# A change to a kernel

A Trainium2 kernel in raw Bass. Each change is traced through the code before it is run; then its result is given, and at the end why.

## The inputs

From the reference program:

~~~python
D_MODEL = 1024
BATCH = 1
SEQ = 512
DEPTH = 1
N_META = 16
BLOCK_Q = 128
A_HEADS = 8
A_HEAD_DIM = 64
A_WIDTH = A_HEADS * A_HEAD_DIM
IDX_HEADS = 8
IDX_DIM = 64
TOPK_MAX = 256
B_HEADS = 8
B_NOPE = 64
B_ROPE = 32
B_V = 64
B_WIDTH = B_HEADS * B_V
Q_LORA = 256
KV_LORA = 128
ROPE_THETA = 10000.0
REL_BUCKETS = 32
REL_MAX_DIST = 128
D_MIX = A_WIDTH + B_WIDTH
IN_SPLITS = (
    A_WIDTH,
    A_WIDTH,
    A_WIDTH,
    A_WIDTH,
    IDX_HEADS * IDX_DIM,
    IDX_DIM,
    IDX_HEADS,
    Q_LORA,
    KV_LORA,
    B_ROPE,
    B_WIDTH,
)
D_IN = sum(IN_SPLITS)
IN_OFFSETS = tuple(int(v) for v in np.cumsum(IN_SPLITS)[:-1])
ALPHA = (2.0 * DEPTH) ** 0.25
BETA = (8.0 * DEPTH) ** -0.25
LN_EPS = 1e-5
RMS_EPS = 1e-6
NEG = float(np.finfo(np.float32).min)
kernel_name = "hymba_dsa_mla_deepnorm"
_drawn_inputs = setup_inputs
def setup_inputs(seed: int = 0) -> dict:
    key = jax.random.key(seed)
    ks = jax.random.split(key, 16)
    f32 = jnp.float32
    nrm = lambda k, shape: jax.random.normal(k, shape, dtype=f32)
    return {
        "x": nrm(ks[0], (BATCH, SEQ, D_MODEL)),
        "meta_tokens": nrm(ks[1], (N_META, D_MODEL)),
        "ln_emb_g": 1.0 + 0.02 * nrm(ks[2], (D_MODEL,)),
        "ln_emb_b": 0.02 * nrm(ks[3], (D_MODEL,)),
        "w_in": nrm(ks[4], (DEPTH, D_MODEL, D_IN)) * D_MODEL ** -0.5,
        "w_uq": nrm(ks[5], (DEPTH, Q_LORA, B_HEADS * (B_NOPE + B_ROPE))) * Q_LORA ** -0.5,
        "q_norm_g": 1.0 + 0.02 * nrm(ks[6], (DEPTH, Q_LORA)),
        "w_ukv": nrm(ks[7], (DEPTH, KV_LORA, B_HEADS * (B_NOPE + B_V))) * KV_LORA ** -0.5,
        "kv_norm_g": 1.0 + 0.02 * nrm(ks[8], (DEPTH, KV_LORA)),
        "rel_bias": 0.2 * nrm(ks[9], (REL_BUCKETS, A_HEADS)),
        "w_out": nrm(ks[10], (DEPTH, D_MIX, D_MODEL)) * (D_MIX ** -0.5) * BETA,
        "ln_post_g": 1.0 + 0.02 * nrm(ks[11], (DEPTH, D_MODEL)),
        "ln_post_b": 0.02 * nrm(ks[12], (DEPTH, D_MODEL)),
    }
def setup_inputs(seed=0):
    import zlib
    import numpy as np
    out = dict(_drawn_inputs(seed))
    spreads = {}
    factors = {'ln_emb_g': 2.732,
     'ln_emb_b': 2.824,
     'q_norm_g': 8.0,
     'kv_norm_g': 8.0,
     'rel_bias': 8.0,
     'ln_post_g': 2.829,
     'ln_post_b': 2.887}
    for name, (base, spread) in spreads.items():
        noise = np.random.default_rng([zlib.crc32(name.encode()), seed]).standard_normal(out[name].shape)
        drawn = base * np.exp(spread * noise) if base else spread * noise
        out[name] = __import__('jax').numpy.asarray(drawn.astype(out[name].dtype))
    for name, factor in factors.items():
        out[name] = (out[name] * factor).astype(out[name].dtype)
    return out
~~~

## The kernel

This version passes the check below. Parts that the changes do not touch are left out, as marked.

~~~python
import math
from contextlib import ExitStack
import concourse.bass as bass
import concourse.mybir as mybir
import numpy as np
F32 = mybir.dt.float32
F32R = mybir.dt.float32r
BF16 = mybir.dt.bfloat16
ALU = mybir.AluOpType
ACT = mybir.ActivationFunctionType
AX_X = mybir.AxisListType.X
P = 128
D = 1024
DC = D // P
META = 16
NQ = 512
T = META + NQ
QT = NQ // P
TILES = [(4, META), (0, P), (1, P), (2, P), (3, P)]
CUT = (512, 512, 512, 320)
HIGH_BY_DVE = (2, 4, 6)
HEADS = 8
HD = 64
PAIRS = HEADS // 2
ROPE = 32
QL = 256
KVL = 128
TOPK = 128
PICKED = TOPK - META
ROUNDS = PICKED // 8
BUCKETS = 32
ALPHA = 2.0 ** 0.25
LN_EPS = 1e-5
RMS_EPS = 1e-6
SCALE_A = HD ** -0.5
SCALE_B = (HD + ROPE) ** -0.5
SCALE_W = HEADS ** -0.5
MASKED = -float(2.0 ** 100)
FUTURE = -1e38
TAKEN = -3.4e38
QA, KA, VA, GA, QI, KI, WI, CQ, CKV, KPE, GB = 0, 512, 1024, 1536, 2048, 2560, 2624, 2632, 2888, 3016, 3048
CHUNKS = [(128 * j, min(128, T - 128 * j)) for j in range(5)]
NK = [META + 128 * (i + 1) for i in range(QT)]
POFF = [0, 144, 416, 816]
PW = 1344
SOFF = [800, 0, 1024, 272]
UNITS = [[3, 1, 0], [2]]
CO = [0, 512, 912, 1184, 1328]
IOFF = [896, 1024, 512, 0]
IW = 1280
VECW = 656
RING = 4
RAW = 3
BLOCKS = ([("cq", 0), ("cq", 1), ("ckv", 0), ("kpe", 0), ("ki", 0)] + [("qi", p) for p in range(PAIRS)]
          + [("gate", c) for c in range(DC)] + [("uqpe", 0), ("uv", 0), ("uqk", 1)])
BLOCKS += [("va", 0), ("va", 1), ("va", 2), ("va", 3), ("uqk", 3)]
for _p in range(PAIRS):
    BLOCKS += [("qa", _p), ("ka", _p)]
BLOCKS += [("out", g) for g in range(8)]
WIDE = {("cq", 0), ("ckv", 0), ("va", 0), ("va", 2)}
EXTRA = [("out", 4), ("out", 5)]
NB = {b: n for n, b in enumerate(BLOCKS)}
UP = [(("uv", 0), 4), (("uqk", 1), 0), (("uqk", 1), 3), (("uqk", 3), 0)]
SLOT, PREV = [], []
_pos, _owner = 0, {}
for _b in BLOCKS:
    if _b in WIDE and _pos % 2:
        _pos += 1
    if _b in EXTRA:
        SLOT.append(RING + EXTRA.index(_b))
        PREV.append(None)
        continue
    SLOT.append(_pos % RING)
    PREV.append(_owner.get(_pos % RING))
    _owner[_pos % RING] = len(SLOT) - 1
    _pos += 1
LOW_BY_DVE = [b in (("out", 0), ("out", 2), ("out", 4)) for b in BLOCKS]
def last_reader(b):
    kind, n = BLOCKS[b]
    return {"cq": ("cq", 0, 4), "ckv": ("ckv", 0, 4), "kpe": ("ckv", 0, 4), "ki": ("ki", 0, 1),
            "uqpe": ("qpe", 1, 1), "uv": ("kn", 0, 1), "uqk": ("kn", 2 if n == 1 else 3, 1), "va": ("va", n // 2, 4),
            "ka": ("ka", n, 1), "out": ("out", n, 3)}.get(kind, (kind, n, 0))
def schedule():
    order, loaded = [], [0]
    def need(block, extra=0):
        while loaded[0] < len(BLOCKS) and (loaded[0] <= NB[block] or extra):
            prev = PREV[loaded[0]]
            if (prev is not None and ("J",) + last_reader(prev) not in order
                    or BLOCKS[loaded[0]] in EXTRA and ("S", 2 * HEADS - 1) not in order):
                assert loaded[0] > NB[block], (block, BLOCKS[prev])
                break
            extra -= loaded[0] > NB[block]
            order.append(("W", loaded[0]))
            loaded[0] += 1
    def job(kind, n=0, m=0, extra=1):
        block = {"cq": ("cq", 1), "ckv": ("kpe", 0), "ki": ("ki", 0), "qpe": ("uqpe", 0), "uv": ("uv", 0),
                 "qn": UP[n % PAIRS][0], "kn": UP[n % PAIRS][0], "va": ("va", 2 * n + 1)}.get(kind, (kind, n))
        need(block)
        order.append(("J", kind, n, m))
        need(block, extra)
    for t in range(5):
        job("cq", 0, t)
    for t in range(5):
        job("ckv", 0, t)
        if t in (1, 4):
            order.append(("RES", t // 4))
    order.append(("RMS",))
    job("ki", 0, 0)
    job("ki", 0, 1)
    job("qi", 0)
    order.append(("RES", 2))
    job("qi", 1)
    order.append(("RES", 3))
    order.append(("LOW", 0))
    job("gate", 0)
    order.append(("LOW", 1))
    rounds = list(range(ROUNDS))
    for h in range(HEADS):
        order.append(("I", h))
        if h in (2, 4):
            job("gate", h // 2)
        if h in (1, 3):
            job("qi", h // 2 + 2)
    for c in range(3, DC):
        job("gate", c)
        order.append(("TOPK", rounds.pop(0)))
        if c in (3, 5):
            order.append(("TOPK", rounds.pop(0)))
    for g in range(2):
        job("qpe", g, 0)
        job("qpe", g, 1)
    order.append(("TOPK", rounds.pop(0)))
    for t in range(5):
        job("uv", 0, t)
    order.append(("ZERO",))
    job("qn", 0)
    job("kn", 0, 0)
    job("kn", 0, 1)
    va = [(g, t) for g in range(2) for t in range(5)]
    outs = [(g, t) for g in range(4) for t in range(QT)]
    for g in range(2 * HEADS):
        p = (g % HEADS) // 2
        more = p + 1 < PAIRS
        if g < HEADS:
            jobs = [("va", *va.pop(0)) for _ in range((2, 1, 1, 1, 2, 1, 2, 0)[g])]
            if g % 2 and more:
                jobs = [("qn", p + 1)] + jobs + [("kn", p + 1, 0), ("kn", p + 1, 1)]
            if g == HEADS - 1:
                jobs = [("qa", 0), ("ka", 0, 0), ("ka", 0, 1)]
        elif more:
            jobs = [("ka", p + 1, 0), ("ka", p + 1, 1)] if g % 2 else [("qa", p + 1)]
        else:
            jobs = [("out", *outs.pop(0)) for _ in range(6)]
        order += [("S", g), ("X", g)]
        values = [("PV", g - 2)] if g >= 2 else []
        if g < HEADS - 1:
            order += [("R", g)]
            if g == 0:
                order.append(("TOPK", rounds.pop(0)))
            if jobs[0][0] == "qn":
                job(*jobs.pop(0), extra=0)
            order += values
            between = jobs[-2:] if g % 2 and more else jobs[-1:]
            jobs = jobs[:-len(between)]
        elif not more:
            order += values
            job(*jobs.pop(0), extra=0)
            order += [("R", g)]
        else:
            order += [("R", g)]
        if g == HEADS - 1:
            order.append(("BIAS",))
        if g >= HEADS - 1:
            between = [] if more else [jobs.pop(), ]
        for j in jobs:
            job(*j, extra=int(j[0] == "out"))
        if g:
            order.append(("TP", g - 1))
        if HEADS - 1 <= g and more:
            order += values
        for j in between:
            job(*j, extra=int(j[0] == "out"))
        if g:
            order.append(("TQ", g - 1))
        need(BLOCKS[0], 2)
        if g < HEADS and rounds:
            order.append(("TOPK", rounds.pop(0)))
        if g == HEADS - 3:
            assert not rounds
            order.append(("MASK",))
        if g == 2 * HEADS - 3:
            order += [("MIX", c) for c in (4, 5, 6, 7)]
        if g == 2 * HEADS - 2:
            order += [("MIX", 0), ("MIX", 1)]
    order += [("TP", 2 * HEADS - 1), ("PV", 2 * HEADS - 2), ("TQ", 2 * HEADS - 1), ("MIX", 2)]
    while outs:
        job("out", *outs.pop(0))
    order.append(("PV", 2 * HEADS - 1))
    need(("out", 5))
    order += [("EARLY", 0), ("EARLY", 1), ("MIX", 3)]
    for t in range(QT):
        job("out", 4, t)
        job("out", 5, t)
        order.append(("LNA", t))
        if t:
            order.append(("LNC", t - 1))
        job("out", 6, t)
        job("out", 7, t)
        order.append(("LNB", t))
    order.append(("LNC", QT - 1))
    return order
ORDER = schedule()
JOBS = [s[1:] for s in ORDER if s[0] == "J"]
NJ = {j: n for n, j in enumerate(JOBS)}
EMPTY = {"cq": (1, 0), "ckv": (1, 0), "ki": (2, 2), "qi": (2, 2), "gate": (1, 0), "qpe": (0, 1), "uv": (1, 0),
         "qn": (1, 1), "kn": (1, 1), "va": (1, 0), "qa": (2, 2), "ka": (4, 4), "out": (0, 1)}
BY_ACT, BY_DVE = [0], [0]
for _j in JOBS:
    BY_ACT.append(BY_ACT[-1] + EMPTY[_j[0]][0])
    BY_DVE.append(BY_DVE[-1] + EMPTY[_j[0]][1])
BLOCK_OF = {"cq": lambda n, m: [("cq", 0), ("cq", 1)], "ckv": lambda n, m: [("ckv", 0), ("kpe", 0)],
            "ki": lambda n, m: [("ki", 0)], "qpe": lambda n, m: [("uqpe", 0)], "uv": lambda n, m: [("uv", 0)],
            "qn": lambda n, m: [UP[n][0]], "kn": lambda n, m: [UP[n][0]],
            "va": lambda n, m: [("va", 2 * n), ("va", 2 * n + 1)]}
MIXED = [s[1] for s in ORDER if s[0] == "MIX"]
LAST_JOB = [NJ[last_reader(_b)] for _b in range(len(BLOCKS))]
LAST_IN_JOB = max(n for n, j in enumerate(JOBS) if j[0] != "out")
TOPK_OPS = 2 * QT
def build(nc, x, meta, ln_emb_g, ln_emb_b, rel_bias, ln_post_g, ln_post_b, weights, gains, onehot, cos_t,
          sin_t, out):
    bias_dram = nc.dram_tensor("bias_by_distance", (HEADS, P, VECW), F32, kind="Internal").ap()
    ctx = ExitStack()
    with ctx:
        def sb(name, shape, dt=F32, into=None):
            return (into or ctx).enter_context(nc.sbuf_tensor(name, shape, dt))
        def sem(name):
            return ctx.enter_context(nc.semaphore(name))
        res = sb("res", [P, QT, D])
        hh = sb("hh", [P, DC, T], F32R)
        hl = sb("hl", [P, DC, T], F32R)
        raw = sb("raw", [P, RAW, DC, P])
        wh = sb("wh", [P, DC, RING * P], F32R)
        wl = sb("wl", [P, DC, RING * P], F32R)
        pr = sb("pr", [P, 2, PW])
        pt = sb("pt", [P, 2, PW])
        mix = sb("mix", [P, DC, NQ])
        v_b = sb("v_b", [P, 5, HEADS * HD])
        qs = sb("qs", [P, 2, 2, NQ], F32R)
        iw = sb("iw", [P, IW])
        mask = sb("mask", [P, PW], BF16)
        ident = sb("ident", [P, P])
        identb = sb("identb", [P, P], BF16)
        causal = sb("causal", [P, 144], BF16)
        tmp = sb("tmp", [P, 2, NQ])
        wi = sb("wi", [P, QT, HEADS])
        top8 = sb("top8", [P, QT, 8])
        st = sb("st", [P, 5, 2, 6])
        mv = sb("mv", [P, 5, 2])
        rstd = sb("rstd", [P, 5])
        nmr = sb("nmr", [P, 5])
        sq = sb("sq", [P, 2, 5])
        rq = sb("rq", [P, 2, 5])
        mx = sb("mx", [P, 2, 4])
        nm = sb("nm", [P, 2, 4])
        den = sb("den", [P, 2, 4])
        rden = sb("rden", [P, 2, 4])
        gain = sb("gain", [P, 2 * DC + 3])
        gcol, bcol = gain[:, 0:DC], gain[:, DC:2 * DC]
        qg, kvg = gain[:, 2 * DC:2 * DC + 2], gain[:, 2 * DC + 2:2 * DC + 3]
        rb = sb("rb", [BUCKETS, HEADS])
        wit = sb("wit", [HEADS, NQ])
        eps_ln = sb("eps_ln", [P, 1])
        eps_rms = sb("eps_rms", [P, 1])
        with ExitStack() as latent:
            k_b = sb("k_b", [96, 2, T], into=latent)
            q_b = sb("q_b", [96, 2, NQ], into=latent)
            cqh = sb("cqh", [P, 2, NQ], F32R, latent)
            cql = sb("cql", [P, 2, NQ], F32R, latent)
            ckh = sb("ckh", [P, T], F32R, latent)
            ckl = sb("ckl", [P, T], F32R, latent)
            qpe = sb("qpe", [P, 2, NQ], into=latent)
            cos_sb = sb("cos_sb", [P, T], into=latent)
            sin_sb = sb("sin_sb", [P, T], into=latent)
        with ExitStack() as output:
            wxh = sb("wxh", [P, DC, 2 * P], F32R, output)
            wxl = sb("wxl", [P, DC, 2 * P], F32R, output)
        sparse = ctx.enter_context(ExitStack())
        bias = sb("bias", [P, HEADS, T], into=sparse)
        ks = sb("ks", [P, 2, 2, T], F32R, sparse)
        pad = sb("pad", [P, 1152], into=sparse)
        with ExitStack() as index:
            ki = sb("ki", [P, 2, T], F32R, index)
            ci = sb("ci", [P, NQ], into=index)
        v_a = sb("v_a", [P, 5, HEADS * HD])
        low = pr[:, :, :].rearrange("p b n -> p (b n)")[:, 0:5 * 456].rearrange("p (t n) -> p t n", t=5)
        x_meta = pt[0:META, 1, 0:D]
        emb_g, emb_b = pt[:, 0, 0:D], pt[:, 1, 0:D]
        post_g, post_b = pr[:, 0, 0:D], pr[:, 1, 0:D]
        oh_sb = iw[0:BUCKETS, 0:VECW]
        vec_sb = mix[0:HEADS, 0:2, :].rearrange("p a n -> p (a n)")[:, 0:VECW]
        ps_s = ctx.enter_context(nc.psum_tensor("ps_s", [P, 1536], F32))
        ps_t = ctx.enter_context(nc.psum_tensor("ps_t", [P, 1024], F32))
        ps_o = ctx.enter_context(nc.psum_tensor("ps_o", [P, 512], F32))
        ps_j = ctx.enter_context(nc.psum_tensor("ps_j", [P, 2, 512], F32))
        x_in = [sem(f"x_in{t}") for t in range(5)]
        par_in = sem("par_in")
        emb_in = sem("emb_in")
        tab_in = sem("tab_in")
        oh_in = sem("oh_in")
        raw_in = [sem(f"raw_in{s}") for s in range(RAW)]
        vec_out = sem("vec_out")
        bias_in = [sem(f"bias_in{h}") for h in range(HEADS)]
        qpe_in = sem("qpe_in")
        post_in = sem("post_in")
        y_out = sem("y_out")
        made = sem("made")
        w_low = sem("w_low")
        w_low_dve = sem("w_low_dve")
        w_high = sem("w_high")
        scaled = sem("scaled")
        res_done = sem("res_done")
        zeroed = sem("zeroed")
        stats = sem("stats")
        root = sem("root")
        xn_done = sem("xn_done")
        x_t = sem("x_t")
        h_aff = sem("h_aff")
        h_high = sem("h_high")
        h_high_act = sem("h_high_act")
        shift = sem("shift")
        ln_pool = sem("ln_pool")
        y_pool = sem("y_pool")
        h_low = sem("h_low")
        meta_s = sem("meta_s")
        vec_mm = sem("vec_mm")
        vec_cp = sem("vec_cp")
        job_mm = sem("job_mm")
        job_act = sem("job_act")
        job_dve = sem("job_dve")
        rope_t = sem("rope_t")
        ssq = sem("ssq")
        low_t = sem("low_t")
        low_act = sem("low_act")
        low_dve = sem("low_dve")
        wi_mm = sem("wi_mm")
        wi_cp = sem("wi_cp")
        i_mm = sem("i_mm")
        i_relu = sem("i_relu")
        i_add = sem("i_add")
        topk = sem("topk")
        masked = sem("masked")
        s_mm = sem("s_mm")
        s_max = sem("s_max")
        s_neg = sem("s_neg")
        e_done = sem("e_done")
        r_done = sem("r_done")
        t_mm = sem("t_mm")
        t_act = sem("t_act")
        t_dve = sem("t_dve")
        o_mm = sem("o_mm")
        o_mix = sem("o_mix")
        mix_h = sem("mix_h")
        mix_l = sem("mix_l")
        ln_s = sem("ln_s")
        y_done = sem("y_done")
        bn_s = sem("bn_s")
        eps = sem("eps")
        kp = sem("kp")
        def hbank(c):
            return (ps_s[:, 512:1024], ps_o[:, :], ps_t[:, 512:1024], ps_j[:, 1, :])[c % 4]
        def lbank(k):
            return (ps_s if k % 2 == 0 else ps_t)[:, 0:T]
        def cells(buf, b):
            kind = BLOCKS[b][0]
            rows = {"uv": 7, "uqk": 6 if BLOCKS[b][1] == 1 else 3}.get(kind, DC)
            cols = {"kpe": 72, "ki": HD}.get(kind, P)
            return buf[:, 0:rows, 0:cols]
        def raw_of(b):
            return cells(raw[:, b % RAW, :, :], b)
        def ring_of(high, b):
            buf, slot = (wh if high else wl), SLOT[b]
            if slot >= RING:
                buf, slot = (wxh if high else wxl), slot - RING
            return cells(buf[:, :, slot * P:slot * P + P], b)
        def low_made(eng, b):
            eng.wait_ge(w_low, LOW_BY_DVE[:b + 1].count(False))
            if any(LOW_BY_DVE[:b + 1]):
                eng.wait_ge(w_low_dve, LOW_BY_DVE[:b + 1].count(True))
        def slot_free(eng, b):
            if PREV[b] is not None:
                eng.wait_ge(job_mm, LAST_JOB[PREV[b]] + 1)
            if SLOT[b] >= RING:
                eng.wait_ge(s_neg, 4 * HEADS)
        def low_part(eng, b, done):
            eng.wait_ge(w_high, b + 1)
            slot_free(eng, b)
            eng.tensor_tensor(ring_of(False, b), raw_of(b), ring_of(True, b).bitcast(F32),
                              ALU.subtract).then_inc(done, 1)
        def high_part(act, b):
            act.wait_ge(raw_in[b % RAW], 16 * (b // RAW + 1))
            slot_free(act, b)
            act.activation(ring_of(True, b), raw_of(b), ACT.Copy).then_inc(w_high, 1)
        def q_free(act, kind, n):
            if kind == "qi" and n >= 2:
                act.wait_ge(i_mm, 3 * (2 * n - 2))
            if kind == "qa":
                act.wait_ge(i_mm, 3 * HEADS)
                if n >= 2:
                    act.wait_ge(s_mm, 2 * (HEADS + 2 * n - 2))
        def k_free(act, n):
            if n:
                act.wait_ge(s_mm, 2 * (HEADS + 2 * n))
            else:
                act.wait_ge(s_mm, 2 * HEADS)
                act.wait_ge(job_mm, NJ["kn", PAIRS - 1, 1] + 1)
                act.wait_ge(rope_t, 2)
                act.wait_ge(low_dve, 5)
                act.wait_ge(qpe_in, 32 * PAIRS)
        block = ctx.enter_context(nc.Block())
        @block.sync
        def _(sp):
# ... lines 422 to 426 left out
            sp.dma_start(oh_sb, onehot).then_inc(oh_in, 16)
            for b in range(len(BLOCKS)):
                if b >= RAW:
                    low_made(sp, b - RAW)
# ... lines 431 to 450 left out
        def _(pool):
# ... lines 452 to 465 left out
            for stage, *arg in ORDER:
                if stage == "W":
                    if not LOW_BY_DVE[arg[0]]:
                        low_part(pool, arg[0], w_low)
                elif stage == "RES":
# ... lines 471 to 497 left out
        def _(act):
            def spread_bias(h):
                src = bass.AP(bias_dram.tensor, h * P * VECW, [[VECW - 1, P], [1, T]])
                act.dma_start(bias[:, h, :], src).then_inc(bias_in[h], 16)
# ... lines 502 to 514 left out
            for c in range(DC):
# ... lines 516 to 518 left out
                act.activation(tmp[:, c % 2, :], hbank(c), ACT.Identity, bias=bcol[:, c:c + 1],
                               scale=gcol[:, c:c + 1]).then_inc(h_aff, 1)
                if c not in HIGH_BY_DVE:
                    act.wait_ge(h_aff, c + 1)
                    act.activation(hh[:, c, META:T], tmp[:, c % 2, :], ACT.Copy).then_inc(h_high_act, 1)
# ... lines 524 to 530 left out
            for stage, *arg in ORDER:
# ... lines 532 to 534 left out
                elif stage == "J":
# ... lines 536 to 559 left out
                    elif kind == "uv":
                        r = CHUNKS[m][1]
                        act.activation(v_b[0:r, m, :], bank[0:r, :], ACT.Copy).then_inc(job_act, 1)
                    elif kind == "qn":
                        act.wait_ge(rope_t, n // 2 + 1)
                        if n:
# ... lines 566 to 569 left out
                        act.activation(q_b[0:HD, 0, :], bank[0:HD, :], ACT.Copy).then_inc(job_act, 1)
                    elif kind == "kn":
                        if n:
                            act.wait_ge(s_mm, 4 * n)
                        act.activation(k_b[0:HD, 0, 264 * m:264 * m + 264], bank[0:HD, 0:264],
                                       ACT.Copy).then_inc(job_act, 1)
                    elif kind == "va":
                        r = CHUNKS[m][1]
                        if n == 0 and m == 0:
                            act.wait_ge(i_mm, 3 * HEADS)
                            act.wait_ge(i_add, 4)
# ... lines 581 to 588 left out
                elif stage == "BIAS":
                    act.wait_ge(vec_out, 16)
                    act.wait_ge(s_mm, 2 * HEADS)
                    act.wait_ge(job_mm, NJ["kn", PAIRS - 1, 1] + 1)
                    act.wait_ge(rope_t, 2)
                    act.wait_ge(low_dve, 5)
# ... lines 595 to 615 left out
                elif stage == "I":
                    h = arg[0]
                    for u in range(3):
                        act.wait_ge(i_mm, 3 * h + u + 1)
                        if h >= 2:
                            act.wait_ge(i_add, 4 * (h - 1))
                        elif h == 0 and u == 0:
                            act.wait_ge(low_t, 4)
                        w = (512, 512, 256)[u]
                        act.activation(pr[:, h % 2, 512 * u:512 * u + w], ps_s[:, 512 * u:512 * u + w],
                                       ACT.Relu).then_inc(i_relu, 1)
                elif stage == "X":
# ... lines 628 to 631 left out
                    for n, i in enumerate(UNITS[0] + UNITS[1]):
                        act.wait_ge(s_neg, 2 * g + (1 if n < 3 else 2))
                        if n == 0 and 2 <= g <= HEADS:
                            act.wait_ge(t_mm, 3 * (g - 1))
                        if n == 0 and g >= 2:
                            act.wait_ge(r_done, 2 * (g - 1))
                        if n == 0 and g < 2:
                            act.wait_ge(i_add, 4 * HEADS)
                        dst = pr[:, k, POFF[i]:POFF[i] + NK[i]]
# ... lines 641 to 673 left out
        def _(dve):
# ... lines 675 to 706 left out
            for c in range(DC):
                if c in HIGH_BY_DVE:
                    dve.wait_ge(h_aff, c + 1)
                    dve.tensor_copy(hh[:, c, META:T], tmp[:, c % 2, :]).then_inc(h_high, 1)
                    dve.wait_ge(h_high, len([d for d in HIGH_BY_DVE if d <= c]))
                else:
                    dve.wait_ge(h_high_act, c + 1 - len([d for d in HIGH_BY_DVE if d <= c]))
                dve.tensor_tensor(hl[:, c, META:T], tmp[:, c % 2, :], hh[:, c, META:T].bitcast(F32),
                                  ALU.subtract).then_inc(h_low, 1)
            for stage, *arg in ORDER:
# ... lines 717 to 719 left out
                elif stage == "J":
# ... lines 721 to 725 left out
                    if kind in ("cq", "ckv"):
                        r, k, w = CHUNKS[m][1], int(kind == "ckv"), (KVL if kind == "ckv" else QL)
                        a = low[0:r, m, QL * k:QL * k + w]
                        dve.wait_ge(job_act, BY_ACT[j + 1])
                        if kind == "cq" and m == 0:
                            dve.wait_ge(made, 6)
                        if k or m:
                            dve.wait_ge(ssq, 5 * k + m)
                        dve.tensor_tensor_reduce(tmp[0:r, 1, 0:w], a, a, 1.0, 0.0, ALU.mult, ALU.add,
# ... lines 735 to 748 left out
                    elif kind == "qpe":
                        tab = sin_sb if m else cos_sb
                        dve.wait_ge(tab_in, 32)
                        if n and not m:
                            dve.wait_ge(rope_t, n)
                        dve.tensor_tensor(tmp[:, m, :], bank, tab[:, META:T], ALU.mult).then_inc(job_dve, 1)
                        if m:
                            dve.wait_ge(job_dve, BY_DVE[j + 1])
                            dve.tensor_tensor(qpe[:, n, :], tmp[:, 0, :], tmp[:, 1, :], ALU.add).then_inc(rope_t, 1)
                    elif kind == "qn":
                        if n:
                            dve.wait_ge(s_mm, 4 * n)
                        dve.tensor_copy(q_b[0:HD, 1, :], bank[HD:P, :]).then_inc(job_dve, 1)
                    elif kind == "kn":
                        if n:
                            dve.wait_ge(s_mm, 4 * n)
# ... lines 765 to 883 left out
                elif stage == "TP":
# ... lines 885 to 895 left out
                    last.then_inc(t_dve, 1)
                elif stage == "PV" and arg[0] % 2:
                    g = arg[0]
                    c = (g // 2 + 4) % 8
# ... lines 900 to 931 left out
        def _(pe):
# ... lines 933 to 952 left out
            def passes(dst, weights, states, rows, flip=False, ready=None, part=(True, True)):
                (wa, wb), (ha, hb) = weights, states
                n, count = 0, 3 * len(rows)
                for r in rows:
                    if ready:
                        ready(r)
                    for w, h in ((wa, ha), (wa, hb), (wb, ha)):
                        a, b = (h(r), w(r)) if flip else (w(r), h(r))
                        last = pe.matmul(dst, a, b, start=n == 0 and part[0], stop=n == count - 1 and part[1])
                        n += 1
                return last
            def both(high, low_, f):
                return (lambda r: f(high, r)), (lambda r: f(low_, r))
            def output_part(n, m, start, end):
                high, low_, s = wh, wl, SLOT[NB["out", n]] * P
                if s >= RING * P:
                    high, low_, s = wxh, wxl, s - RING * P
                base = 4 if n < 4 else 0
                def ready(i):
                    pe.wait_ge(mix_h, MIXED.index(base + i) + 1)
                    pe.wait_ge(mix_l, MIXED.index(base + i) + 1)
                dst = ps_j[:, NJ["out", n, m] % 2, 0:256].rearrange("p (a n) -> p a n", a=2)
                return passes(dst, both(high, low_, lambda x, i: x[:, 2 * i:2 * i + 2, s:s + P]),
                              both(hh, hl, lambda x, i: x[:, base + i, m * P:m * P + P]), range(start, end),
                              flip=True, ready=ready if n in (0, 4, 5) and m == 0 else None, part=(start == 0, end == 4))
            for stage, *arg in ORDER:
                if stage == "EARLY":
# ... lines 980 to 986 left out
                elif stage == "J":
# ... lines 988 to 999 left out
                    if kind in ("cq", "ckv", "va", "out"):
                        w = {"cq": QL, "ckv": 200, "va": 256, "out": 256}[kind]
                        if kind == "out":
                            early = n in (4, 5) and m == 0
                            last = output_part(n, m, 3 if early else 0, 4)
                        else:
# ... lines 1006 to 1012 left out
                    elif kind in ("ki", "ka"):
                        r = HD if kind == "ki" else P
                        last = passes(bank[0:r, 0:264], both(wh, wl, lambda x, c: x[:, c, s:s + r]),
                                      both(hh, hl, lambda x, c: x[:, c, 264 * m:264 * m + 264]), range(DC))
                    elif kind in ("qpe", "qn"):
                        if kind == "qpe" and n == 0 and m == 0:
                            pe.wait_ge(low_act, 2)
                            pe.wait_ge(low_dve, 2)
                        row = (4 * m + 2 * n) if kind == "qpe" else UP[n][1]
                        last = passes(bank, both(wh, wl, lambda x, c: x[:, row + c, s:s + P]),
                                      both(cqh, cql, lambda x, c: x[:, c, :]), range(2))
                    elif kind == "kn":
                        last = passes(bank[:, 0:264], both(wh, wl, lambda x, c: x[:, UP[n][1] + 2, s:s + P]),
                                      both(ckh, ckl, lambda x, c: x[:, 264 * m:264 * m + 264]), range(1))
# ... lines 1027 to 1075 left out
                elif stage == "S":
                    g = arg[0]
                    e = g % 2
                    p = (g % HEADS) // 2
                    if g < HEADS and e == 0:
                        n = NJ["kn", p, 1] + 1
                        pe.wait_ge(job_act, BY_ACT[n])
                        pe.wait_ge(job_dve, BY_DVE[n])
                        pe.wait_ge(qpe_in, 32 * (p + 1))
                        if p == 0:
                            pe.wait_ge(low_dve, 5)
                    if g >= HEADS and e == 0:
                        n = max(NJ["ka", p, 1], NJ["qa", p, 0]) + 1
                        pe.wait_ge(job_act, BY_ACT[n])
# ... lines 1090 to 1147 left out
                elif stage == "PV":
# ... lines 1149 to 1154 left out
                    if g == HEADS:
                        pe.wait_ge(job_act, BY_ACT[NJ["va", 1, 4] + 1])
                    if e == 0 and g:
                        pe.wait_ge(o_mix, g // 2)
                    pe.wait_ge(t_act, 2 * g + 2)
# ... lines 1160 to 1165 left out
def weight_blocks(w_in, w_uq, w_ukv, w_out):
    got = np.zeros((len(BLOCKS), P, DC, P), np.float32)
    win = w_in[0].reshape(DC, P, -1).transpose(1, 0, 2)
    wout = w_out[0].reshape(DC, P, -1).transpose(1, 0, 2)
# ... lines 1170 to 1182 left out
        elif kind in ("uv", "uqk"):
# ... lines 1184 to 1199 left out
def tables():
    half = BUCKETS // 2
    k = np.arange(VECW)
    dist = np.maximum(np.where(k <= T, NK[-1] - P - k, NK[-1] - P + VECW - k), 0)
    far = half + (np.log(np.maximum(dist, 1).astype(np.float32) / np.float32(half))
                  / np.float32(math.log(128 / half)) * np.float32(BUCKETS - half)).astype(np.int32)
    bucket = np.where(dist < half, dist, np.minimum(far, BUCKETS - 1))
    onehot = (np.arange(BUCKETS)[:, None] == bucket[None, :]).astype(np.float32)
    freq = np.float32(10000.0) ** (-np.arange(0, ROPE, 2, dtype=np.float32) / np.float32(ROPE))
    ang = np.arange(T, dtype=np.float32)[None, :] * freq.astype(np.float32)[:, None]
    cos, sin = np.cos(ang), np.sin(ang)
    return onehot, np.tile(np.concatenate([cos, cos]), (4, 1)), np.tile(np.concatenate([-sin, sin]), (4, 1))
NAMES = ["x", "meta_tokens", "ln_emb_g", "ln_emb_b", "rel_bias", "ln_post_g", "ln_post_b"]
def kernel(**inputs):
# ... lines 1214 to 1223 left out
    args = [nc.dram_tensor(n, a.shape, mybir.dt.from_np(a.dtype), kind="ExternalInput").ap()
            for n, a in arrays.items()]
    out = nc.dram_tensor("out", (1, NQ, D), F32, kind="ExternalOutput").ap()
# ... lines 1227 to 1230 left out
~~~

## The check

Each version is built for the chip and then run in the instruction-level simulator with its race detector on. The run must end, and the outputs must be finite and agree with the reference within bounds. A version can fail by a data race, a semaphore race, a deadlock, NaN or inf, wrong values, a read of memory that it has not written, or a refusal by the build. The simulator fills memory that was never written with NaN and refuses most reads of bytes that still belong to an earlier tile.

## Change 1, to the kernel above

~~~diff
--- before.py
+++ after.py
@@ -124,7 +124,7 @@
     for c in range(3, DC):
         job("gate", c)
         order.append(("TOPK", rounds.pop(0)))
-        if c in (3, 5):
+        if c == 5:
             order.append(("TOPK", rounds.pop(0)))
     for g in range(2):
         job("qpe", g, 0)
@@ -144,7 +144,7 @@
         if g < HEADS:
             jobs = [("va", *va.pop(0)) for _ in range((2, 1, 1, 1, 2, 1, 2, 0)[g])]
             if g % 2 and more:
-                jobs = [("qn", p + 1)] + jobs + [("kn", p + 1, 0), ("kn", p + 1, 1)]
+                jobs = [("qn", p + 1), ("kn", p + 1, 0), ("kn", p + 1, 1)] + jobs
             if g == HEADS - 1:
                 jobs = [("qa", 0), ("ka", 0, 0), ("ka", 0, 1)]
         elif more:
@@ -160,8 +160,6 @@
             if jobs[0][0] == "qn":
                 job(*jobs.pop(0), extra=0)
             order += values
-            between = jobs[-2:] if g % 2 and more else jobs[-1:]
-            jobs = jobs[:-len(between)]
         elif not more:
             order += values
             job(*jobs.pop(0), extra=0)
@@ -170,22 +168,21 @@
             order += [("R", g)]
         if g == HEADS - 1:
             order.append(("BIAS",))
-        if g >= HEADS - 1:
-            between = [] if more else [jobs.pop(), ]
+        between = [] if HEADS <= g and more and g % 2 == 0 else [jobs.pop()]
         for j in jobs:
             job(*j, extra=int(j[0] == "out"))
         if g:
             order.append(("TP", g - 1))
-        if HEADS - 1 <= g and more:
-            order += values
         for j in between:
             job(*j, extra=int(j[0] == "out"))
+        if HEADS - 1 <= g and (more or g == HEADS - 1):
+            order += values
         if g:
             order.append(("TQ", g - 1))
         need(BLOCKS[0], 2)
         if g < HEADS and rounds:
             order.append(("TOPK", rounds.pop(0)))
-        if g == HEADS - 3:
+        if g == HEADS - 2:
             assert not rounds
             order.append(("MASK",))
         if g == 2 * HEADS - 3:
~~~

### Trace

1. The diff, hunk by hunk.
   - Gate loop: `if c in (3, 5)` becomes `if c == 5`, so one `TOPK` entry moves later.
   - Jobs of odd g below HEADS with `more`: `kn` comes before `va`. This touches k_b, v_a and the two ps_j banks.
   - The per-branch `between` split of g below 7 is removed.
   - `between` is now one popped job, except for even g of 8 and above with `more`, where it is empty. `values` is appended after `between`, under `HEADS - 1 <= g and (more or g == HEADS - 1)`. This touches PV, hence ps_o, pt, mix, o_mm and o_mix.
   - `MASK` and its assert move from g == 5 to g == 6.

2. Does the TOPK count still close? ROUNDS = 112 / 8 = 14. The gate loop c = 3..7 pops 5, plus 1 at c = 5, giving 6. The one after qpe gives 7 and the one at g = 0 after R gives 8. The tail `if g < HEADS and rounds` pops at g = 0..5, giving 14. At g = 6 `rounds` is empty, so `assert not rounds` holds. Before the change the total was 9, then g = 0..4. The counts agree.

3. MASK at the end of g = 6: the mask tile serves the sparse half, which starts at g = 8, and the entry still precedes S(7). The MASK body is left out. Its place after the last TOPK and before g = 8 is unchanged in relation.

4. Does `kn` moved ahead of `va` hurt k_b? At g = 1 the list is qn(1), kn(1,0), kn(1,1), va. qn is popped early. The single `jobs.pop()` then takes va, so the loop issues both kn jobs before TP(0), and va follows. The evictions carry `act.wait_ge(s_mm, 4 * n)`: n = 1 asks 4, which at two increments per S, as `2 * HEADS` for eight heads implies, is S(0) and S(1). Both precede in ORDER. At g = 5, kn(3) asks 12, which S(5) supplies. k_b is overwritten only after its readers, so this closes.

5. Do the weight slots still load in time? The positions give va0 slot 0, va1 slot 1, va2 slot 2, va3 slot 3 and uqk3 slot 0 with previous owner va0. Its last reader va(0,4) is the fifth va job: g = 0 issues two and g = 1, 2, 3 one each, so it comes at g = 3. qn(3) needs uqk3 at g = 5. va3 waits on uqk1, whose last reader kn(2,1) comes at g = 3, while va(1,0) comes at g = 4. qa0 and ka0 at g = 7 follow va(0,4) and va(1,4). The asserts in `need` hold.

6. Even g below 7: g = 0 has two va, one in the loop and one in `between`. g = 2 has one, all in `between`. g = 4 and g = 6 match the old split. For odd g in 9..13, ka(.,0) goes before TP and ka(.,1) after, then `values`. For even g in 8..12, qa stays in the loop. For g = 14 and 15, `jobs.pop()` is as before, and the new condition is false there (`more` is false and g is not 7), so PV is issued once by the `elif`.

7. How many times is `values` appended at g = 7? p = (7 % 8) // 2 = 3, so `more` is 4 < 4, false. g < HEADS - 1 is false, so the `elif not more:` branch runs: `order += values`, then qa. That branch is context in the diff and remains. `values` is [("PV", 5)]. Later `if HEADS - 1 <= g and (more or g == HEADS - 1): order += values` is true at g = 7 through its second term, so ("PV", 5) is appended again. The old condition, `HEADS - 1 <= g and more`, was false there. ORDER therefore holds PV(5) twice:
   S7, X7, PV5, qa, R7, BIAS, ka0, TP6, ka1, PV5, TQ6.

8. What does the second PV(5) do? Pool, ACT, DVE and PE each walk ORDER.
   - On PE, g = 5 and e = 1, so `if e == 0 and g: pe.wait_ge(o_mix, g // 2)` is skipped. `pe.wait_ge(t_act, 2 * g + 2)` asks 12, long since met.
   - PE then issues the value matmuls for head 5 into the attention output accumulator again, and increments its completion count beyond plan.
   - On DVE, `elif stage == "PV" and arg[0] % 2` also runs twice, reading the result for c = (2 + 4) % 8 = 6 and publishing another mix. Its wait lines are left out.

9. Could the existing counts order that second DVE read against the second PE write? A count computed from g alone is the same number in both visits, and the first PV(5) already reached it. The second DVE visit follows the ka1 eviction in its queue. That eviction waits for ka1's job_mm, and ka1 precedes the second PV(5) on PE. Nothing printed makes DVE wait for the second pass. DVE may read the ps_o bank while PE writes it. The Trainium skill's PSUM page says the hardware does not arbitrate a TensorE write against a VectorE read on one bank and quadrant, and that it must be guarded by semaphore.

10. Is the next PV safe instead? At g = 8, PV(6) has e = 0 and waits `o_mix` 3. If DVE's odd visits each publish one, PV(1), PV(3) and the first PV(5) make 3. The second visit's increment, the fourth, is not awaited, so PV(6) can write ps_o while DVE is still in its second read. From there every o_mix wait for 4 or more, and any o_mm wait counted by g, is met one step early: PV(8) asks 4, which the duplicate already gives before PV(7) is evicted. The slack persists for the second half.

11. Could it be a hang instead? The duplicates only add increments, and the waits are `wait_ge`, so no wait is starved. The build sees no illegal operand, and no tile grows. Finite wrong values may follow from the early waits, but the unordered accesses come first.

12. Weighing: the reordering of kn, va, TOPK and MASK closes on s_mm, the slot walk and the count of 14. The doubled PV(5) at g = 7 is built on every schedule. It leaves a PE write and a DVE read of the output accumulator unordered, and lets later PVs overtake the eviction. The forecast is a data race in PSUM; the hidden o_mm lines are the remaining uncertainty.

Verdict before the run: it fails with a data race (chance of passing: 5 in 100).

### Result

The version failed with a data race.

~~~text
PsumBankConflict: PSUM bank conflict (core 0): DVE READ(ps_o) and the earlier PE WRITE(ps_o) both use PSUM bank 5, partitions 64-95, and nothing orders them: the earlier instruction is PE instruction #1306 and engine DVE is only synchronized with PE instructions through #1302.
Prior Instruction I-4068 :  PE Matmult out=[dt.float32@ps_o_set+33136:[[512, 64], [1, 144]]] in=[dt.float32@pt_set+2528:[[2688, 128], [1, 144]], dt.float32@v_b_set+1856:[[2560, 128], [1, 64]]] start_tensor_calc=False stop_tensor_calc=False tile_size=(128, 64) tile_position=(0, 64) 
Current Instruction I-1955 : DVE TensorTensor wait:S[job_act]>=29 out=[dt.float32@mix_set+3072:[[4096, 128], [1, 512]]] in=[dt.float32@ps_o_set:[[512, 128], [1, 512]], dt.float32@mix_set+3072:[[4096, 128], [1, 512]]] op=AluOpType.mult  update:S[o_mix]++1
~~~

## Trying a fix

Steps 7 to 9 found it: `mix_set+3072` is c = 6, and PE instruction #1306 reads `v_b_set+1856`, head 5's columns, so `ps_o` belongs to the doubled PV(5). Dropping `or g == HEADS - 1` leaves one visit at g = 7, in its proven place.

~~~diff
--- before.py
+++ after.py
@@ -176,5 +176,5 @@
         for j in between:
             job(*j, extra=int(j[0] == "out"))
-        if HEADS - 1 <= g and (more or g == HEADS - 1):
+        if HEADS - 1 <= g and more:
             order += values
         if g:
~~~

At g = 7 `more` is false, so PV(5) is issued only by the `elif` branch, and every head has one PV, so counts taken from g hold again. The moved kn, va, TOPK and MASK entries and the later ka(.,1) at g = 9, 11 and 13 stay. Their printed waits precede them in ORDER. The remaining risk is a left-out wait, such as one in MASK or TP, that relied on the old order; it looks small. Chance of passing: 85 in 100.

The patched version passed the check.

The pass confirms that one PV(5) at g = 7 removes the reported conflict, and it also covers the moved kn, va, TOPK and MASK entries, though no run tested each of them alone; no chip run was made. The patch cures the fault and adds no wait. It gives up the part of the change that put `values` of g = 7 after ka1: PV(5) is left only before qa, where it stood before the change.

## Why change 1 failed

The rule is that a wait whose count is computed from g holds for one visit per head: the first visit has already met it, so it orders nothing in a second. Before the change only the `elif not more:` branch appended `values` at g = 7, because the later append also asked for `more`; that kept PV(5) single.

The skill's PSUM page decides the chip: a TensorE write against a VectorE read of one bank and quadrant at the same time raises an error, so a chip can be harmed (not run). The second in-place multiply into mix would also give wrong values (not run).

The trace in hindsight. Step 7 decided it: it found the second append of ("PV", 5) and gave the order of g = 7 correctly. Steps 8 and 9 gave the colliding engines and the buffer.

Steps 8 to 10 rested on left-out lines: the PV bodies on DVE and PE, and the ka eviction. The message settles part of the doubt: the DVE instruction of PV(5) increments o_mix by 1, and DVE is ordered only through #1302. It does not say which visit the PE write belongs to. Step 11 left out that the repeated in-place multiply alone spoils mix. Step 10's slack in o_mix is absent from the patched version, because PV(5) occurs once there.

To carry over. When an edit to a generated schedule adds or widens a condition that appends a stage, evaluate every branch at the boundary trip (here g = 7) and count each stage in the order: a duplicate meets waits whose counts were computed from its index.
